# A change to a kernel

A Trainium2 kernel in raw Bass. Each change is traced through the code before it is run; then its result is given, and at the end why.

## The inputs

From the reference program:

~~~python
D_MODEL = 1024
BATCH = 1
SEQ = 1024
DEPTH = 2
DEC_BATCH = 1
DEC_SEQ = 64
PAST_LEN = 256
CHUNK = 64
MIX_W = D_MODEL
W_A = MIX_W // 2
W_B = MIX_W - W_A
HD_A = 64
N_HEADS_A = W_A // HD_A
N_KV_A = 2
N_IDX = 4
IDX_DIM = 64
MAX_TOPK = 256
HD_B = 128
N_HEADS_B = W_B // HD_B
Q_BLOCK = 128
ROPE_THETA = 10000.0
EPS = 1e-6
IDX_SCALE = (IDX_DIM ** -0.5) * (N_IDX ** -0.5)
IN_SIZES = (W_A, N_KV_A * HD_A, N_KV_A * HD_A, W_A,
            N_IDX * IDX_DIM, IDX_DIM, N_IDX,
            W_B, W_B, W_B, W_B)
IN_W = sum(IN_SIZES)
kernel_name = 'hymba_dsa_retention_stream_step'
_drawn_inputs = setup_inputs
def setup_inputs(seed: int = 0) -> dict:
    key = jax.random.key(seed)
    ks = jax.random.split(key, 16)
    f32 = jnp.float32
    D = D_MODEL
    return {
        'x_prompt': jax.random.normal(ks[0], (BATCH, SEQ, D), f32),
        'x_sample': jax.random.normal(ks[1], (DEC_BATCH, DEC_SEQ, D), f32),
        'cache_k_a': jax.random.normal(ks[2], (DEPTH, DEC_BATCH, PAST_LEN, N_KV_A, HD_A), f32),
        'cache_v_a': jax.random.normal(ks[3], (DEPTH, DEC_BATCH, PAST_LEN, N_KV_A, HD_A), f32),
        'cache_kidx_a': jax.random.normal(ks[4], (DEPTH, DEC_BATCH, PAST_LEN, IDX_DIM), f32),
        'state_s_b': 0.5 * jax.random.normal(ks[5], (DEPTH, DEC_BATCH, N_HEADS_B, HD_B, HD_B), f32),
        'c_prompt': jax.random.normal(ks[6], (BATCH, D), f32),
        'c_sample': jax.random.normal(ks[7], (DEC_BATCH, D), f32),
        'w_ada': 0.5 * (D ** -0.5) * jax.random.normal(ks[8], (DEPTH, D, 3 * D), f32),
        'b_ada': 0.02 * jax.random.normal(ks[9], (DEPTH, 3 * D), f32),
        'g_pre': 1.0 + 0.05 * jax.random.normal(ks[10], (DEPTH, D), f32),
        'w_in': (D ** -0.5) * jax.random.normal(ks[11], (DEPTH, D, IN_W), f32),
        'w_out': (MIX_W ** -0.5) * jax.random.normal(ks[12], (DEPTH, MIX_W, D), f32),
        'g_post': 1.0 + 0.05 * jax.random.normal(ks[13], (DEPTH, D), f32),
    }
def setup_inputs(seed=0):
    import zlib
    import numpy as np
    out = dict(_drawn_inputs(seed))
    spreads = {}
    factors = {}
    for name, (base, spread) in spreads.items():
        noise = np.random.default_rng([zlib.crc32(name.encode()), seed]).standard_normal(out[name].shape)
        drawn = base * np.exp(spread * noise) if base else spread * noise
        out[name] = __import__('jax').numpy.asarray(drawn.astype(out[name].dtype))
    for name, factor in factors.items():
        out[name] = (out[name] * factor).astype(out[name].dtype)
    return out
~~~

## The kernel

This version passes the check below. Parts that the changes do not touch are left out, as marked.

~~~python
from contextlib import ExitStack
import numpy as np
import concourse.bass as bass
from concourse import mybir
ALU = mybir.AluOpType
ACT = mybir.ActivationFunctionType
F32 = mybir.dt.float32
F32R = mybir.dt.float32r
BF16 = mybir.dt.bfloat16
I32 = mybir.dt.int32
P = 128
D = 1024
KT = D // P
DEPTH = 2
SEQ = 1024
DEC = 64
PAST = 256
PT_ = SEQ // P
NT = PT_ + 1
SAMPLE = PT_
CHUNK = 64
HD = 64
TURN_QUARTER = 2
QUARTERS = 4
NKV = 2
GROUP = 4
NHB = 4
TOPK = 256
TOPK_S = min(TOPK, (PAST + DEC) // 4)
EPS = 1e-6
ATT_SCALE = HD ** -0.5
# ... lines 32 to 41 left out
SAMPLE_KEYS = SEQ
KEY_BLOCKS = PT_ + PAST // P + 1
SAMPLE_BLOCK = KEY_BLOCKS - 1
NKEYS = KEY_BLOCKS * P
# ... lines 46 to 49 left out
COLUMN = {t: n for n, t in enumerate(ON_DVE + ON_ACT)}
# ... lines 51 to 55 left out
def lct(g):
    return g // (NCH * NT), g // NT % NCH, g % NT
def kind(g):
    return KIND[lct(g)[1]] if 0 <= g < STEPS else None
# ... lines 60 to 62 left out
        if kind(g) in kinds:
# ... lines 64 to 69 left out
GATES = ordinals(("gate",))
HILO = ordinals(("idx", "att"))
ROPE_STEPS = sorted(ROPE)
RET_STEPS = sorted(RET)
HILO_STEPS = sorted(HILO)
ATT_STEPS = sorted(ATT)
def blocks_of(t):
    return (0, t + 1) if t < SAMPLE else (PT_, KEY_BLOCKS - PT_)
def valid_keys(t):
    return (t + 1) * P if t < SAMPLE else PAST + DEC
def key_parts(n):
    return [(a, min(512, n - a)) for a in range(0, n, 512)]
# ... lines 82 to 132 left out
def has_cache_turn(i):
    return kind(i) in ("idx", "att") and lct(i)[2] == SAMPLE - 1
# ... lines 135 to 164 left out
ADA_QUOTA = {**{t: 4 for t in range(3, NT)},
             **{step_of(0, RET0, 1) + 2 * n: 4 for n in range(NHB * NT // 2 - 1)}}
def ada_slices(g):
    before = sum(n for k, n in ADA_QUOTA.items() if k < g)
# ... lines 169 to 193 left out
    turns, logits = ["vec"], []
# ... lines 195 to 229 left out
RAWS = 3
# ... lines 231 to 241 left out
    if kind(g) not in ("ret", "gate"):
# ... lines 243 to 261 left out
class Ring:
    def __init__(self, banks, at, full, taken):
        self.banks, self.at, self.full, self.taken = banks, at, full, taken
    def place(self, key):
        return self.at[key] % len(self.banks), self.at[key] // len(self.banks)
    def bank(self, key):
        return self.banks[self.place(key)[0]]
    def wait_free(self, eng, key):
        slot, turn = self.place(key)
        if turn:
            eng.wait_ge(self.taken[slot], turn)
    def wait_full(self, eng, key):
        slot, turn = self.place(key)
        eng.wait_ge(self.full[slot], turn + 1)
    def wait_taken(self, eng, key):
        slot, turn = self.place(key)
        eng.wait_ge(self.taken[slot], turn + 1)
    def filled(self, ins, key):
        ins.then_inc(self.full[self.place(key)[0]], 1)
    def take(self, ins, key):
        ins.then_inc(self.taken[self.place(key)[0]], 1)
class Stores:
    def __init__(self, sem):
        self.sem, self.issued = sem, 0
    def add(self, dma):
        dma.then_inc(self.sem, 16)
        self.issued += 16
    def wait(self, eng):
        if self.issued:
            eng.wait_ge(self.sem, self.issued)
def build(nc, x_prompt, x_sample, cache_k_a, cache_v_a, cache_kidx_a, state_s_b, c_prompt, c_sample,
# ... lines 293 to 296 left out
    with ExitStack() as ctx:
        def sb(name, shape, dt=F32):
            return ctx.enter_context(nc.sbuf_tensor(name, shape, dt))
        def sem(name):
            return ctx.enter_context(nc.semaphore(name))
        mixed_dram = nc.dram_tensor("mixed_dram", (NT, P, D), F32, kind="Internal").ap()
        gates_dram = nc.dram_tensor("gates_dram", (NT, P, 512), F32, kind="Internal").ap()
        x_dram = nc.dram_tensor("x_dram", (NT, P, D), F32, kind="Internal").ap()
# ... lines 305 to 309 left out
        keys_hi = sb("keys_hi", [P, NKEYS], F32R)
        keys_lo = sb("keys_lo", [P, NKEYS], F32R)
        queries = sb("queries", [P, 2, GROUP, P], F32R)
# ... lines 313 to 315 left out
        U = sb("U", [P, 6016])
        cos_b = sb("cos_b", [P, PT_, 64])
        sin_b = sb("sin_b", [P, PT_, 2, 64])
        ident = sb("ident", [P, P])
# ... lines 320 to 323 left out
        by_cos_sin = sb("by_cos_sin", [P, 640])
# ... lines 325 to 327 left out
        post_gate = sb("post_gate", [P, DEPTH, KT, 2])
# ... lines 329 to 338 left out
        minus_half = sb("minus_half", [P, 1])
        input_mean = sb("input_mean", [P, 2, 1])
# ... lines 341 to 346 stand in the diff
        qkT = U[:, 1920:2688].rearrange("p (s n) -> p s n", s=3)
        attm = U[:, 2688:2944].rearrange("p (s n) -> p s n", s=2)
        k_dec = U[:, 2944:3200].rearrange("p (s n) -> p s n", s=2)
        state = U[:, 3200:3584].rearrange("p (s n) -> p s n", s=3)
        state_in = U[:, 3584:3712]
        state_out = U[:, 3712:3968].rearrange("p (s n) -> p s n", s=2)
        found = U[:, 3968:4992].bitcast(BF16).rearrange("p (s n) -> p s n", s=2)
        above = U[:, 3968:4992]
        tested = [U[:, 5504:6016].bitcast(BF16), probsT_more[:, 0:512].bitcast(BF16)]
# ... lines 356 to 361 left out
        probs = [U[:, 0:1024], U[:, 1024:2048], U[:, 3456:4480], probs_last]
        values = U[:, 2048:2048 + 2 * KEY_BLOCKS * HD].rearrange("p (n b e) -> p n b e", n=2, e=HD)
        probsT = [part.rearrange("p (h n) -> p h n", h=2)
                  for part in (U[:, 4480:5504], *(probsT_more[:, a:a + 1024] for a in (0, 1024, 2048)))]
        out_T = U[:, 5504:5760]
        bn6 = probs_last[:, 512:548].rearrange("p (s n) -> p s n", n=6)
# ... lines 368 to 374 stand in the diff
        square_dump = rows[:, 0, :].bitcast(BF16)[:, 0:512]
        relu = [U[:, 4096:4608], U[:, 4608:5120], U[:, 5120:5632], probs_last[:, 0:512]]
        xt_slots = [U[:, 0:1024], U[:, 1024:2048], probsT_more[:, 2048:3072]]
# ... lines 378 to 380 left out
        xn_slots = [U[:, 2048:3072], U[:, 3072:4096], probsT_more[:, 0:1024]]
        mixed = [score[:, 3584:4096], score[:, 4096:4608]]
        gate_rows = [U[:, 4096:5120], probsT_more[:, 1024:2048]]
# ... lines 384 to 397 left out
        def bank(name):
            return ctx.enter_context(nc.psum_tensor(name, [P, 512], F32))
# ... lines 400 to 436 left out
        sample_summed = sem("sample_summed")
        rope_done = sem("rope_done")
# ... lines 439 to 446 stand in the diff
        logit_full = [sem(f"logit_full{n}") for n in range(RB)]
        logit_taken = [sem(f"logit_taken{n}") for n in range(RB)]
# ... lines 449 to 467 left out
        dve_done = sem("dve_done")
# ... lines 469 to 478 left out
        turns = Ring(turn_banks, TURN_AT, turn_full, turn_taken)
# ... lines 480 to 482 left out
        def turns_of(g):
            return idx_turns if kind(g) == "idx" else turns
        def ada_row(n):
# ... lines 486 to 491 stand in the diff
            return P if t < SAMPLE else DEC
        def x_slot(n):
# ... lines 494 to 504 left out
        def wait_x(eng, n):
            eng.wait_ge(x_landed[x_slot(n)], 16 * (len(x_before(n)) + 1))
# ... lines 507 to 525 left out
        def wait_keys_free(eng, g):
            n = HILO[g]
            last_use = n - n % NT - 2 if n % NT < SAMPLE else n - NT
            for m in {n - 2, last_use}:
                if m >= 0:
                    j = HILO_STEPS[m]
                    t = lct(j)[2]
# ... lines 533 to 538 stand in the diff
        block = ctx.enter_context(nc.Block())
        @block.sync
        def _(sp):
# ... lines 542 to 550 left out
            def load_raw(n):
# ... lines 552 to 554 left out
                dst = w_raw[:, n % RAWS, :]
# ... lines 556 to 564 left out
                elif KIND[c] == "att":
                    n_ = c - ATT0
                    sp.dma_start(dst[:, 0:256], src[:, 256 * n_:256 * (n_ + 1)]).then_inc(raw_landed[n % RAWS], 16)
# ... lines 568 to 595 left out
            for dst, src in ((cos_b, t_cos_b), (sin_b, t_sin_b), (causal, t_causal)):
                sp.dma_start(dst[:], src).then_inc(tables_landed, 16)
# ... lines 598 to 608 left out
            for i in range(-1, STEPS + 2):
# ... lines 610 to 619 left out
                if kind(i) in ("idx", "att"):
# ... lines 621 to 624 left out
                    if kind(i) == "idx":
                        dst = ki_prompt[l, 0, t * P:(t + 1) * P, :] if t < SAMPLE else ki_sample[l, 0]
                    else:
                        h = c - ATT0
                        dst = k_prompt[l, 0, t * P:(t + 1) * P, h, :] if t < SAMPLE else k_sample[l, 0, :, h, :]
                        blk = t if t < SAMPLE else SAMPLE_BLOCK
                        vdst = v_prompt[l, 0, t * P:(t + 1) * P, h, :] if t < SAMPLE else v_sample[l, 0, :, h, :]
                        value_stores.add(sp.dma_start(vdst, values[0:n, h, blk, :]))
# ... lines 633 to 641 stand in the diff
                          .then_inc(cache_landed, 16)
                    if kind(i + 1) == "att":
# ... lines 644 to 656 left out
                if kind(j) == "ret" and lct(j)[2] in (SAMPLE - 1, SAMPLE):
                    l, c, t = lct(j)
                    logits.wait_taken(sp, ("kv", j))
                    dst = s_prompt if t < SAMPLE else s_sample
# ... lines 661 to 700 left out
                if kind(i) == "out" and lct(i)[1] == OUT1:
# ... lines 702 to 704 left out
                    if l == DEPTH - 1:
                        dst = y_prompt[0, t * P:(t + 1) * P, :] if t < SAMPLE else y_sample[0]
                    else:
                        dst = x_dram[t] if t < SAMPLE else x_dram[t, 0:DEC, :]
# ... lines 709 to 729 left out
        def _(pe):
            def ada(bank_, grp, k, src):
                at = 32 * ((grp + k) % 4)
                nc.tensor.matmul(bank_[at:at + 32, :], silu_c[:, k, :], src, start=(k < 4), stop=(k >= 4),
                                 skip_group_check=True).then_inc(ada_used, 1)
            def ada_columns(out, row):
                for q in range(4):
                    ins = nc.tensor.matmul(out[:, 2 * q:2 * q + 2], row[:, q * P:(q + 1) * P], cols[:, 4, 0:2],
                                           start=True, stop=True, skip_group_check=True)
                return ins
            def turn(key, pieces, ring=turns):
                ring.wait_free(pe, key)
                for n, piece in enumerate(pieces):
                    ins = nc.tensor.transpose(ring.bank(key)[:, n * P:(n + 1) * P], piece, ident[:])
                ring.filled(ins, key)
# ... lines 745 to 770 left out
            def dot_keys(i, q):
# ... lines 772 to 775 left out
                ring = ring_of(g)
# ... lines 777 to 783 left out
                for h, p in heads:
                    ring.wait_free(pe, ("l", g, h, p))
# ... lines 786 to 817 left out
            def turn_back(g):
                pe.wait_ge(out_taken, out_ordinal(g) + 1)
                turn(("o", g), [out_T[:, b * P:(b + 1) * P] for b in (0, 1)])
# ... lines 821 to 829 stand in the diff
                if dots_at(g + 1, q):
                    dot_keys(g + 1, q)
                if kind(g) == "ret" and q == 1:
                    turns.wait_taken(pe, ("q", g))
                    qk = qkT[:, RET[g] % 3, :]
                    logits.wait_free(pe, ("att", g))
                    logits.filled(nc.tensor.matmul(logits.bank(("att", g))[:, 0:P], qk[:, P:2 * P], qk[:, 0:P],
                                                   start=True, stop=True), ("att", g))
# ... lines 838 to 849 left out
            def late(g):
# ... lines 851 to 855 left out
                logits.wait_taken(pe, ("att", g))
                ins = nc.tensor.matmul(out_bank[:, 0:P], attm[:, r % 2, :], rows[:, ROPE[g] % 4, 256:384],
                                       start=True, stop=(t == 0))
                if t:
                    if t == SAMPLE:
                        pe.wait_ge(state_landed, 16 * (r // NT + 1))
                        before = state_in
                    else:
                        logits.wait_taken(pe, ("kv", g - 1))
                        before = state[:, r % 3, :]
# ... lines 866 to 893 left out
            def turn_group(n):
                grp = FIRST_GROUPS[n]
                pe.wait_ge(ada_rows_ready, n + 1)
                ada_columns(out_bank[:, 8 * grp:8 * grp + 8], ada_rows[grp]).then_inc(ada_turned, 1)
# ... lines 898 to 906 left out
            for i in range(-1, STEPS + 2):
                for q in range(QUARTERS):
                    if i + 1 < STEPS:
                        project(i + 1, q)
                    if q == (2 if kind(i + 1) == "idx" else 1):
                        for a in ada_slices(i + 1):
                            pe.wait_ge(more_landed[a % ADA_SLOTS], 16 * (a // ADA_SLOTS + 1))
                        for a in ada_slices(i + 1):
                            l, grp, k = ADA_LATER[a]
                            if k == 0 and a:
                                pe.wait_ge(ada_copied, a // KT)
# ... lines 918 to 926 stand in the diff
                        late(i - 2)
                    if q == QUARTERS - 1 and mixed_turn(i):
                        l, t = mixed_turn(i)
                        for u in (0, 1):
                            pe.wait_ge(mixed_landed[u], 16 * (l * NT + t + 1))
                            turn(("mix", l, t, u), [mixed[u][:, b * P:(b + 1) * P] for b in range(4)])
                    middle(i - 1, q)
                    if q == TURN_QUARTER and kind(i) in ("idx", "ret", "att"):
                        pe.wait_ge(rope_done, ROPE[i] + 1)
                        src = turned[:, ROPE[i] % 2, :]
                        turn(("q", i), [src[:, 0:P], src[:, P:2 * P]] +
                             ([] if kind(i) == "ret" else
                              [src[:, 256:384]]), turns_of(i))
                    if q == TURN_QUARTER and has_cache_turn(i):
                        n = sum(1 for k in range(i + 1) if has_cache_turn(k))
                        pe.wait_ge(cache_landed, 32 * n)
                        turn(("cache", i), [cache_rows[:, b].rearrange("p s e -> p (s e)") for b in range(2)])
                for l, t in hidden_turns(i):
                    turn_hidden(l, t)
                if gate_spread(i):
                    l, s = gate_spread(i)
# ... lines 948 to 959 stand in the diff
                act.dma_start(dst[:], src).then_inc(rows_landed, 16)
            r = 0
# ... lines 962 to 977 left out
            def square(src, total, signal, value, dump):
                if squared:
                    act.wait_ge(*squared[-1])
                nc.scalar.activation(dump, src, ACT.Square, scale=D ** -0.5, accum_out=total).then_inc(signal, 1)
                squared.append((signal, value))
            def split_weights(s):
# ... lines 984 to 991 left out
                nc.scalar.activation(w_hi[:, s % WS, 0:w], w_raw[:, n % RAWS, 0:w], ACT.Copy).then_inc(w_hi_ready, 1)
            def split_hidden(l, t):
                if l:
                    act.wait_ge(proj_done, step_of(l - 1, OUT1, t) + 1)
                for u in (0, 1):
                    turns.wait_taken(act, ("h", l, t, u))
                    nc.scalar.activation(high_half(t, u), by_slice(xn(l, t)[:, u * 512:(u + 1) * 512], t),
                                         ACT.Copy).then_inc(h_hi_ready, 1)
            def take_projection(g):
# ... lines 1001 to 1003 left out
                if kind(g - 1) == "idx" and kind(g) == "ret":
                    act.wait_ge(proj_taken, g)
                if t == SAMPLE:
                    w = WIDTH[c]
# ... lines 1008 to 1013 stand in the diff
                    ro = ROPE[g]
                    if ro >= 4:
# ... lines 1016 to 1018 left out
                    dst = rows[:, ro % 4, :]
                if kind(g) == "idx":
# ... lines 1021 to 1026 left out
                elif kind(g) == "ret":
# ... lines 1028 to 1034 left out
                    nc.scalar.activation(dst[:, 0:384], src[:, 0:384], ACT.Copy).then_inc(proj_taken, 1)
                elif kind(g) == "gate":
                    n = GATES[g]
                    before = sum(1 for k in GATES if k < g and lct(k)[2] % 2 == t % 2)
                    if before:
                        act.wait_ge(gate_stored[t % 2], 16 * before)
                    nc.scalar.activation(gate_a[:, t % 2, :], src[:], ACT.Silu).then_inc(proj_taken, 1)
                elif kind(g) == "att":
                    blk = t if t < SAMPLE else SAMPLE_BLOCK
                    nc.scalar.activation(values[:, c - ATT0, blk, :], src[:, 320:384], ACT.Copy)
                    nc.scalar.activation(dst[:, 0:320], src[:, 0:320], ACT.Copy).then_inc(proj_taken, 1)
                else:
                    half = c - OUT0
                    if half == 0:
                        dst = y0[:, t, :]
                        if t == 0:
                            act.wait_ge(neg_ready, (ATT[g - 3] + 1) * GROUP)
                    else:
                        dst = y1[t % 2]
                        if t >= 2:
                            act.wait_ge(x_new, l * NT + t - 1)
                    if g == STEPS - 1:
                        square(src[:], squares[:, t, 0, half:half + 1], last_squared, 1, square_dump)
                        nc.scalar.activation(dst, src[:], ACT.Copy).then_inc(proj_taken, 1)
# ... lines 1059 to 1067 left out
            def take_turn(g):
                ring = turns_of(g)
                ring.wait_full(act, ("q", g))
                src = ring.bank(("q", g))
                if kind(g) == "ret":
# ... lines 1073 to 1075 left out
                    turns.take(nc.scalar.activation(qkT[:, r % 3, :], src[:, 0:256], ACT.Copy), ("q", g))
                    t = lct(g)[2]
                    which, h = 3 if t == SAMPLE else 2, lct(g)[1] - RET0
                    if r >= 2:
                        logits.wait_full(act, ("kv", RET_STEPS[r - 2]))
# ... lines 1081 to 1102 stand in the diff
                    key = ("p", g, h, p)
                    u = PART_AT[g, p]
# ... lines 1105 to 1107 left out
                    turns.take(nc.scalar.activation(probsT[2 * (u % 2) + h // 2][:, h % 2, 0:m], turns.bank(key)[:, 0:m],
                                                    ACT.Copy), key)
            def copy_out(g):
# ... lines 1111 to 1113 left out
                nc.scalar.activation(out_T[:], out_bank[:, 0:256], ACT.Copy).then_inc(out_taken, 1)
            def middle(g, q):
# ... lines 1116 to 1131 left out
                if n is not None:
# ... lines 1133 to 1137 left out
                    nc.scalar.activation(probs[n % 4][:, 0:w], probs[n % 4][:, 0:w], ACT.Exp,
                                         bias=neg_max[:, n % 4:n % 4 + 1], scale=ATT_SCALE,
                                         accum_out=row_sum[:, ATT[g] % 3, h:h + 1]).then_inc(probs_ready, 1)
            def test_bit(g):
                l, b = lct(g)[0], tested_bit(g)
                for t in ON_ACT:
# ... lines 1144 to 1151 left out
                    elif n == 1:
                        turns.wait_full(act, ("ada", EARLY_GROUPS[-1]))
                    col = COLUMN[t]
                    nc.scalar.activation(tested[n % 2][:, 0:valid_keys(t)], scores(t)[:, 0:valid_keys(t)], ACT.Sign,
                                         bias=cand[:, col:col + 1].bitcast(F32) if b else 0.0, scale=-1.0,
                                         accum_out=cnt[:, col:col + 1]).then_inc(tested_act, 1)
# ... lines 1158 to 1166 left out
            def copy_group(n):
                grp = FIRST_GROUPS[n]
                act.wait_ge(ada_used, KT * (n + 1))
                nc.scalar.activation(ada_rows[grp], ada_banks[grp][:], ACT.Copy).then_inc(ada_rows_ready, 1)
            def split_half(u):
                turns.wait_taken(act, ("h", 0, 0, u))
                nc.scalar.activation(high_half(0, u), by_slice(xn(0, 0)[:, u * 512:(u + 1) * 512], 0),
                                     ACT.Copy).then_inc(h_hi_ready, 1)
# ... lines 1175 to 1191 left out
            for i in range(-1, STEPS + 2):
                if i < 0:
                    split_hidden(0, 1)
# ... lines 1195 to 1201 stand in the diff
                        late(i - 2)
                        if 0 <= i < STEPS and tested_bit(i) is not None:
                            test_bit(i)
                    if q == QUARTERS - 1 and mixed_turn(i):
                        l, t = mixed_turn(i)
                        act.wait_ge(proj_done, step_of(l, OUT0 - 1, t) + 1)
                        for u in (0, 1):
                            key = ("mix", l, t, u)
                            turns.wait_full(act, key)
                            nc.scalar.activation(high_half(t, u), by_slice(turns.bank(key)[:], t),
                                                 ACT.Copy).then_inc(mix_hi_ready, 1)
# ... lines 1213 to 1224 left out
                if i + 1 < STEPS and ada_group(i + 1) is not None:
# ... lines 1226 to 1229 left out
                    if n:
                        turns.wait_full(act, ("ada", n - 1))
                    nc.scalar.activation(ada_row(n), spare[:], ACT.Copy).then_inc(ada_copied, 1)
# ... lines 1233 to 1260 left out
        def _(pool):
            def lower_weights(s):
# ... lines 1263 to 1266 left out
                nc.gpsimd.tensor_tensor(w_lo[:, s % WS, 0:w], w_raw[:, n % RAWS, 0:w],
                                        w_hi[:, s % WS, 0:w].bitcast(F32), ALU.subtract).then_inc(w_lo_ready, 1)
            def lower_hidden(l, t):
                for u in (0, 1):
# ... lines 1271 to 1276 stand in the diff
                n = roots[0]
                pool.wait_ge(means_ready, n + 1)
                nc.gpsimd.tensor_tensor(rstd[:, n % 2, lo:hi], means[:, n % 2, lo:hi],
                                        minus_half[:].to_broadcast([P, hi - lo]), ALU.pow).then_inc(rstd_ready, 1)
# ... lines 1281 to 1293 left out
            def input_diagonal(l, t):
# ... lines 1295 to 1297 left out
                nc.gpsimd.tensor_scalar(input_mean[:, s, :], q[:, 0:1], q[:, 1:2], EPS, ALU.add,
                                        ALU.add).then_inc(input_summed, 1)
# ... lines 1300 to 1329 left out
            for i in range(-1, STEPS + 2):
# ... lines 1331 to 1347 left out
                for s in late_slices(i + 1):
                    lower_weights(s)
# ... lines 1350 to 1355 stand in the diff
                if roots_ret(i - 1) is not None:
                    gate_retained(roots_ret(i - 1))
        @block.vector
        def _(dve):
            done = [0]
            last = [None]
            def do(ins):
                ins.then_inc(dve_done, 1)
                done[0] += 1
                last[0] = (dve_done, done[0])
                return done[0]
            def signal(ins, sem_, value):
                ins.then_inc(sem_, 1)
                last[0] = (sem_, value)
            def take(ring, ins, key):
                ring.take(ins, key)
                slot, turn = ring.place(key)
                last[0] = (ring.taken[slot], turn + 1)
            def fence():
                if last[0] is not None:
                    dve.wait_ge(*last[0])
# ... lines 1377 to 1392 left out
            def rope(g):
                l, c, t = lct(g)
                ro = ROPE[g]
                heads, half = (2, 64) if kind(g) == "ret" else (5, 32)
                w = heads * 2 * half
                at = t if t < SAMPLE else PAST // P
                cs = cos_b[:, at, 0:64:64 // half].unsqueeze(1).to_broadcast([P, heads * 2, half])
                sn = sin_b[:, at, :, 0:64:64 // half].unsqueeze(1).to_broadcast([P, heads, 2, half])
                src = rows[:, ro % 4, 0:w]
                if kind(g) == "idx":
                    src = proj[g % 2][:, 0:w]
# ... lines 1404 to 1409 stand in the diff
                                           src.rearrange("p (h n) -> p h n", n=half), cs, ALU.mult))
                ins = nc.vector.tensor_tensor(by_sin[:, 0:w].rearrange("p (h s n) -> p h s n", s=2, n=half),
                                              src.rearrange("p (h s n) -> p h s n", s=2, n=half)[:, :, ::-1, :], sn,
                                              ALU.mult)
                if kind(g) == "idx":
                    signal(ins, proj_taken, g + 1)
                else:
                    do(ins)
                if ro >= 2:
                    turns_of(ROPE_STEPS[ro - 2]).wait_full(dve, ("q", ROPE_STEPS[ro - 2]))
                    if keys_stored_before(g):
                        dve.wait_ge(key_stored[ro % 2], keys_stored_before(g))
                fence()
                if kind(g) != "ret":
                    do(nc.vector.tensor_tensor(turned[:, ro % 2, 320:384], by_cos[:, 256:320], by_sin[:, 256:320],
# ... lines 1425 to 1448 stand in the diff
                parts = key_parts(valid_keys(t))
                for h, p in dots_at(g + 1, q):
# ... lines 1451 to 1454 left out
                    src, acc = relu[n % RELUS][:, 0:m], dst[:, a:a + m]
                    if h == 0:
                        fence()
                        ins = nc.vector.tensor_scalar(acc, src, w, None, ALU.mult)
                    else:
                        dve.wait_ge(relu_used, weighed[p])
                        ins = nc.vector.scalar_tensor_tensor(acc, src, w, acc, ALU.mult, ALU.add)
# ... lines 1462 to 1498 left out
            def settle_bit(g):
# ... lines 1500 to 1502 left out
                for t in ON_ACT:
                    at, most = slice(COLUMN[t], COLUMN[t] + 1), float(valid_keys(t) - 2 * TOPK)
# ... lines 1505 to 1509 left out
                for t in ON_ACT:
                    at = slice(COLUMN[t], COLUMN[t] + 1)
                    if b == 0:
                        ins = nc.vector.tensor_scalar(cand[:, at], rej[:, at], 1 << 30, None, ALU.bitwise_xor)
                    else:
                        ins = nc.vector.scalar_tensor_tensor(cand[:, at], rej[:, at], bit >> 1, cand[:, at],
                                                             ALU.bitwise_xor, ALU.bitwise_xor)
                    signal(ins, bit_settled, tests_before(l, b, t) + 1)
            def settle_value(t):
                n = valid_keys(t)
                s, at = scores(t)[:, 0:n], cand[:, COLUMN[t]:COLUMN[t] + 1].bitcast(F32)
# ... lines 1521 to 1534 left out
            def finish_mask(t, sample_step):
                j = COLUMN[t]
                n = valid_keys(t)
                s, at = scores(t)[:, 0:n], cand[:, j:j + 1].bitcast(F32)
# ... lines 1539 to 1555 left out
            def retain(g):
# ... lines 1557 to 1562 left out
                logits.wait_full(dve, ("att", g))
                take(logits, nc.vector.scalar_tensor_tensor(attm[:, r % 2, :], logits.bank(("att", g))[:, 0:P],
                                                            cols[:, 1, h:h + 1], causal[:], ALU.mult, ALU.mult),
                     ("att", g))
# ... lines 1567 to 1570 left out
                else:
                    if t == SAMPLE:
                        dve.wait_ge(state_landed, 16 * (r // NT + 1))
                        before, keep = state_in, gamma ** DEC
                    else:
                        logits.wait_taken(dve, ("kv", g - 1))
                        before, keep = state[:, r % 3, :], gamma ** P
# ... lines 1578 to 1583 left out
                    ins = nc.vector.scalar_tensor_tensor(after, before, keep, kv, ALU.mult, ALU.add)
# ... lines 1585 to 1618 left out
            def finish_attention(g):
# ... lines 1620 to 1626 left out
                dst = att_out[:, n % 2, :]
# ... lines 1628 to 1685 left out
            def both(ap):
                return ap.to_broadcast([P, KT, 2])
            def modulate(l, src, a, what, dst):
                sums = src[:, 2 * a:2 * a + 2 * KT].rearrange("p (k s) -> p k s", s=2)
                return nc.vector.tensor_tensor(dst[:, l], sums, both(column(l, 0)[:, what * KT:(what + 1) * KT, :]), ALU.add)
            def modulate_group(n):
                l, grp = ADA_GROUPS[n]
                what, k = grp // 2, grp % 2 * 4
                key = ("ada", n)
# ... lines 1695 to 1702 stand in the diff
                    if ada_group(i) == len(ADA_GROUPS) - 1:
                        fence()
                        do(nc.vector.scalar_tensor_tensor(pre_scale[:, 1], pre_scale[:, 1], 1.0, both(column(1, 1)),
                                                          ALU.add, ALU.mult))
                        do(nc.vector.tensor_tensor(post_gate[:, 0], post_gate[:, 0], both(column(0, 2)), ALU.mult))
                        signal(nc.vector.tensor_tensor(post_gate[:, 1], post_gate[:, 1], both(column(1, 2)), ALU.mult),
# ... lines 1709 to 1715 left out
            def modulate_half(u):
                k = slice(4 * u, 4 * u + 4)
                dve.wait_ge(ada_turned, 2 * u + 2)
                for what, dst in ((0, pre_shift), (1, pre_scale)):
                    at = 16 * what + 8 * u
                    bias = column(0, 0)[:, what * KT + 4 * u:what * KT + 4 * u + 4, :].to_broadcast([P, 4, 2])
                    ins = nc.vector.tensor_tensor(dst[:, 0, k, :],
# ... lines 1723 to 1738 left out
            for i in range(-1, STEPS + 2):
# ... lines 1740 to 1755 left out
                half = len(passes_here) // 2
                if 0 <= j < STEPS and tested_bit(j) is not None:
                    settle_bit(j)
                for q in range(QUARTERS):
                    if q == 0 and kind(i) in ("idx", "ret", "att"):
                        rope(i)
                    if q == 0:
                        for n in kept + passes_here[:half]:
                            count_pass(n)
                    if q == 0 and last_residual(i):
                        add_residual(lct(i)[0] - 1, SAMPLE, unit)
# ... lines 1767 to 1772 stand in the diff
                        retain(j)
                    if kind(j) == "att":
                        row_maxima(j, q)
                    if att_step(i, q, BACK_SLOT) is not None:
# ... lines 1777 to 1786 stand in the diff
                    take_group(i)
                behind = passes_here[half:]
# ... lines 1789 to 1851 left out
~~~

## The check

Each version is built for the chip and then run in the instruction-level simulator with its race detector on. The run must end, and the outputs must be finite and agree with the reference within bounds. A version can fail by a data race, a semaphore race, a deadlock, NaN or inf, wrong values, a read of memory that it has not written, or a refusal by the build. The simulator fills memory that was never written with NaN and refuses most reads of bytes that still belong to an earlier tile.

## Change 1, to the kernel above

~~~diff
--- before.py
+++ after.py
@@ -341,6 +341,7 @@
         input_root = sb("input_root", [P, 2, 1])
         means = sb("means", [P, 2, 3])
         rstd = sb("rstd", [P, 2, 3])
+        ada_sums = sb("ada_sums", [P, 4, 2])
         squares = sb("squares", [P, NT + XLAG, 2, 2])
         o_raw = U[:, 0:768].rearrange("p (s n) -> p s n", s=6)
         gate_b = U[:, 768:1920].rearrange("p (s n) -> p s n", s=9)
@@ -368,7 +369,9 @@
         mean_var = probs_last[:, 548:560].rearrange("p (s n) -> p s n", n=2)
         by_cos, by_sin = by_cos_sin[:, 0:320], by_cos_sin[:, 320:640]
         sample_low = by_cos_sin[0:DEC, 0:512]
+        raw_turn = by_cos_sin[:, 0:384]
         cache_rows = U[:, 5760:6016].rearrange("p (b c e) -> p b c e", b=2, c=2)
+        cache_turn = U[:, 5760:6016]
         vec_rows = U[:, 5632:5760]
         gate_in = score[:, 2560:3072].rearrange("p (s n) -> p s n", s=2)
         att_out = score[:, 3072:3584].rearrange("p (s n) -> p s n", s=2)
@@ -439,8 +442,12 @@
         index_weights_ready = sem("index_weights_ready")
         turn_full = [sem(f"turn_full{n}") for n in range(RB)]
         turn_taken = [sem(f"turn_taken{n}") for n in range(RB)]
-        high_turned = sem("high_turned")
-        high_cached = sem("high_cached")
+        queries_high = sem("queries_high")
+        queries_split = sem("queries_split")
+        keys_high = sem("keys_high")
+        keys_split = sem("keys_split")
+        cache_high = sem("cache_high")
+        cache_split = sem("cache_split")
         first_quarter = sem("first_quarter")
         idx_turned = sem("idx_turned")
         idx_turn_taken = sem("idx_turn_taken")
@@ -486,6 +493,10 @@
             return ada_row_idx if n in EARLY_GROUPS else ada_row_ret
         def ring_of(g):
             return att_logits if kind(g) == "att" else logits
+        def cache_ordinal(g):
+            return sum(1 for k in range(g + 1) if has_cache_turn(k))
+        def splits_before(g):
+            return sum(1 for k in HILO if k < g)
         def hidden_half(l, t, u):
             return 2 * (l * NT + t) + u
         def tokens(t):
@@ -533,6 +544,11 @@
                     if kind(j) == "att" or t in SEARCHED:
                         held = valid_keys(t) if kind(j) == "idx" else blocks_of(t)[1] * P
                         ring_of(j).wait_full(eng, ("l", j, 3, len(key_parts(held)) - 1))
+        def wait_cache_free(eng, g):
+            if HILO[g] >= NT:
+                j = HILO_STEPS[HILO[g] - NT + 1]
+                n = valid_keys(SAMPLE) if kind(j) == "idx" else blocks_of(SAMPLE)[1] * P
+                ring_of(j).wait_full(eng, ("l", j, 3, len(key_parts(n)) - 1))
         def raw_value(n):
             return 16 * sum(2 if RAW[m][0] == "w" and KIND[RAW[m][1] // KT % NCH] == "att" else 1
                             for m in range(n % RAWS, n + 1, RAWS))
@@ -633,9 +649,8 @@
                     key_stores[ROPE[i] % 2].add(sp.dma_start(dst, src[0:n, :]))
                 if kind(i + 1) in ("idx", "att") and lct(i + 1)[2] == 2:
                     l, c, t = lct(i + 1)
-                    before = [k for k in range(i + 1) if has_cache_turn(k)]
-                    if before:
-                        turns.wait_full(sp, ("cache", before[-1]))
+                    if cache_ordinal(i):
+                        sp.wait_ge(cache_split, cache_ordinal(i))
                     src = cache_kidx_a[l, 0] if kind(i + 1) == "idx" else cache_k_a[l, 0, :, c - ATT0, :]
                     for copy in (0, 1):
                         sp.dma_start(cache_rows[:, :, copy, :], src.rearrange("(b p) e -> p b e", p=P))\
@@ -821,9 +836,10 @@
             def middle(g, q):
                 t = lct(g)[2]
                 if q == 0 and (kind(g) == "idx" and t in SEARCHED or kind(g) == "att"):
-                    turns_of(g).wait_taken(pe, ("q", g))
+                    pe.wait_ge(queries_split, HILO[g] + 1)
+                    pe.wait_ge(keys_split, HILO[g] + 1)
                     if t == SAMPLE:
-                        turns.wait_taken(pe, ("cache", g - 1))
+                        pe.wait_ge(cache_split, cache_ordinal(g))
                 values_first = q == QUARTERS - 1
                 if att_head(g + 1, q, TURN_SLOT) is not None and not values_first:
                     turn_probs(att_head(g + 1, q, TURN_SLOT), False)
@@ -918,9 +934,8 @@
                             ada(spare, grp, k, ada_more[:, a % ADA_SLOTS, :])
                     if q == group_quarter(i) and 0 <= i < STEPS and ada_group(i) is not None:
                         n = ada_group(i)
-                        turns.wait_free(pe, ("ada", n))
                         pe.wait_ge(ada_copied, n + 1)
-                        turns.filled(ada_columns(turns.bank(("ada", n))[:, 0:8], ada_row(n)), ("ada", n))
+                        turn(("ada", n), [ada_row(n)[:, b * P:(b + 1) * P] for b in range(4)])
                     if i == -1 and q == 1:
                         turn_hidden(0, 1)
                     if q == 0:
@@ -948,12 +963,7 @@
                     pe.wait_ge(mods_ready, 1)
                     for u in (0, 1):
                         key = ("gg", l, s, u)
-                        turns.wait_free(pe, key)
-                        for b in range(4):
-                            col = post_gate[:, l, 4 * u + b, s:s + 1].to_broadcast([P, P])
-                            ins = nc.tensor.matmul(turns.bank(key)[:, b * P:(b + 1) * P], col, ident[:],
-                                                   start=True, stop=True)
-                        turns.filled(ins, key)
+                        turn(key, [post_gate[:, l, 4 * u + b, s:s + 1].to_broadcast([P, P]) for b in range(4)])
         @block.scalar
         def _(act):
             for dst, src in ((ident, t_ident), (cols, t_cols)):
@@ -1008,6 +1018,9 @@
                     if g // NT:
                         act.wait_ge(sample_summed, g // NT)
                     act.wait_ge(rope_done, sum(1 for k in ROPE if k < g))
+                    if splits_before(g):
+                        act.wait_ge(queries_split, splits_before(g))
+                        act.wait_ge(keys_split, splits_before(g))
                     nc.scalar.activation(sample_low[:, 0:w], src[DEC:P, 0:w], ACT.Copy).then_inc(low_copied, 1)
                     act.wait_ge(sample_summed, g // NT + 1)
                 if kind(g) in ("idx", "ret", "att"):
@@ -1081,22 +1094,22 @@
                     nc.scalar.activation(k_dec[:, r % 2, :], turned[:, ROPE[g] % 2, P:2 * P], ACT.Copy,
                                          scale=cols[:, which, h:h + 1]).then_inc(k_dec_ready, 1)
                     return
-                t = lct(g)[2]
-                blk = t if t < SAMPLE else SAMPLE_BLOCK
+                n = HILO[g]
+                if n:
+                    act.wait_ge(queries_split, n)
+                    act.wait_ge(keys_split, n)
+                ring.take(nc.scalar.activation(raw_turn, src[:, 0:384], ACT.Copy), ("q", g))
+                ring.wait_taken(act, ("q", g))
                 wait_keys_free(act, g)
                 for half in (0, 1):
                     at = slice(HD * half, HD * half + HD)
-                    nc.scalar.activation(queries[at, HILO[g] % 2, half::2, :],
-                                         src[at, 0:256].rearrange("p (h n) -> p h n", n=P), ACT.Copy)
-                nc.scalar.activation(keys_hi[:, blk * P:(blk + 1) * P], src[:, 256:384], ACT.Copy).then_inc(high_turned, 1)
+                    ins = nc.scalar.activation(queries[at, n % 2, half::2, :],
+                                               raw_turn[at, 0:256].rearrange("p (h n) -> p h n", n=P), ACT.Copy)
+                ins.then_inc(queries_high, 1)
             def take_cache(g):
                 turns.wait_full(act, ("cache", g))
-                if HILO[g] >= NT:
-                    j = HILO_STEPS[HILO[g] - NT + 1]
-                    n = valid_keys(SAMPLE) if kind(j) == "idx" else blocks_of(SAMPLE)[1] * P
-                    ring_of(j).wait_full(act, ("l", j, 3, len(key_parts(n)) - 1))
-                nc.scalar.activation(keys_hi[:, SAMPLE_KEYS:SAMPLE_KEYS + PAST],
-                                     turns.bank(("cache", g))[:, 0:PAST], ACT.Copy).then_inc(high_cached, 1)
+                turns.take(nc.scalar.activation(cache_turn, turns.bank(("cache", g))[:, 0:PAST], ACT.Copy),
+                           ("cache", g))
             def take_probs(n):
                 g, h = head(n)
                 for p, (a, m) in enumerate(att_parts(g)):
@@ -1195,7 +1208,7 @@
                 if early_slice(i + 1) is not None:
                     split_weights(early_slice(i + 1))
                 for q in range(QUARTERS):
-                    if q == 2:
+                    if q == 1:
                         for s in late_slices(i + 1):
                             split_weights(s)
                     if q == 0:
@@ -1271,6 +1284,25 @@
                     pool.wait_ge(h_hi_ready, hidden_half(l, t, u) + 1)
                     nc.gpsimd.tensor_tensor(low_half(t, u), by_slice(xn(l, t)[:, u * 512:(u + 1) * 512], t),
                                             high_half(t, u).bitcast(F32), ALU.subtract).then_inc(h_lo_ready, 1)
+            def split_keys(g):
+                n, t = HILO[g], lct(g)[2]
+                blk = t if t < SAMPLE else SAMPLE_BLOCK
+                at = slice(blk * P, (blk + 1) * P)
+                turns_of(g).wait_taken(pool, ("q", g))
+                wait_keys_free(pool, g)
+                nc.gpsimd.tensor_copy(keys_hi[:, at], raw_turn[:, 256:384]).then_inc(keys_high, 1)
+                pool.wait_ge(keys_high, n + 1)
+                nc.gpsimd.tensor_tensor(keys_lo[:, at], raw_turn[:, 256:384], keys_hi[:, at].bitcast(F32),
+                                        ALU.subtract).then_inc(keys_split, 1)
+            def split_cache(g):
+                n = cache_ordinal(g)
+                at = slice(SAMPLE_KEYS, SAMPLE_KEYS + PAST)
+                turns.wait_taken(pool, ("cache", g))
+                wait_cache_free(pool, g)
+                nc.gpsimd.tensor_copy(keys_hi[:, at], cache_turn).then_inc(cache_high, 1)
+                pool.wait_ge(cache_high, n)
+                nc.gpsimd.tensor_tensor(keys_lo[:, at], cache_turn, keys_hi[:, at].bitcast(F32),
+                                        ALU.subtract).then_inc(cache_split, 1)
             roots = [0]
             ret_units = []
             def take_roots(lo, hi):
@@ -1350,6 +1382,10 @@
                 for l, t in hidden_turns(i - 1):
                     if l == 0 and i >= 0:
                         lower_hidden(l, t)
+                if kind(i) in ("idx", "att"):
+                    split_keys(i)
+                if has_cache_turn(i):
+                    split_cache(i)
                 if roots_ret(i) is not None:
                     ret_units.append(roots[0])
                     take_roots(0, 3)
@@ -1404,6 +1440,9 @@
                     dve.wait_ge(index_weights_ready, l * NT + t + 1)
                 else:
                     dve.wait_ge(proj_taken, g + 1)
+                if splits_before(g):
+                    dve.wait_ge(queries_split, splits_before(g))
+                    dve.wait_ge(keys_split, splits_before(g))
                 if ro:
                     dve.wait_ge(rope_done, ro)
                 do(nc.vector.tensor_tensor(by_cos[:, 0:w].rearrange("p (h n) -> p h n", n=half),
@@ -1425,24 +1464,17 @@
                                                ALU.add))
                 signal(nc.vector.tensor_tensor(turned[:, ro % 2, 0:w], by_cos[:, 0:w], by_sin[:, 0:w], ALU.add),
                        rope_done, ro + 1)
-            def lower_turned(g):
-                ring, t = turns_of(g), lct(g)[2]
-                blk = t if t < SAMPLE else SAMPLE_BLOCK
-                at = slice(blk * P, (blk + 1) * P)
-                src = ring.bank(("q", g))
-                dve.wait_ge(high_turned, HILO[g] + 1)
+            def lower_queries(g):
+                n = HILO[g]
+                dve.wait_ge(queries_high, n + 1)
                 for half in (0, 1):
                     have, other = (slice(HD * h, HD * h + HD) for h in (half, 1 - half))
-                    do(nc.vector.tensor_tensor(queries[other, HILO[g] % 2, half::2, :],
-                                               src[have, 0:256].rearrange("p (h n) -> p h n", n=P),
-                                               queries[have, HILO[g] % 2, half::2, :].bitcast(F32), ALU.subtract))
-                take(ring, nc.vector.tensor_tensor(keys_lo[:, at], src[:, 256:384], keys_hi[:, at].bitcast(F32),
-                                                   ALU.subtract), ("q", g))
-            def lower_cache(g):
-                at = slice(SAMPLE_KEYS, SAMPLE_KEYS + PAST)
-                dve.wait_ge(high_cached, sum(1 for k in range(g + 1) if has_cache_turn(k)))
-                take(turns, nc.vector.tensor_tensor(keys_lo[:, at], turns.bank(("cache", g))[:, 0:PAST],
-                                                    keys_hi[:, at].bitcast(F32), ALU.subtract), ("cache", g))
+                    ins = nc.vector.tensor_tensor(queries[other, n % 2, half::2, :],
+                                                  raw_turn[have, 0:256].rearrange("p (h n) -> p h n", n=P),
+                                                  queries[have, n % 2, half::2, :].bitcast(F32), ALU.subtract)
+                    if half == 0:
+                        do(ins)
+                signal(ins, queries_split, n + 1)
             def weigh_relus(g, q):
                 t = lct(g)[2]
                 dst = scores(t)
@@ -1695,8 +1727,12 @@
                 dst = (pre_shift, pre_scale, post_gate)[what][:, l, k:k + 4, :]
                 bias = column(l, 0)[:, what * KT + k:what * KT + k + 4, :].to_broadcast([P, 4, 2])
                 turns.wait_full(dve, key)
-                take(turns, nc.vector.tensor_tensor(dst, turns.bank(key)[:, 0:8].rearrange("p (k s) -> p k s", s=2),
-                                                    bias, ALU.add), key)
+                fence()
+                take(turns, nc.vector.tensor_reduce(
+                    ada_sums[:], turns.bank(key)[:].rearrange("p (k g n) -> p k n g", g=4, n=32)[:, :, 0:2, :],
+                    mybir.AxisListType.X, ALU.add), key)
+                fence()
+                do(nc.vector.tensor_tensor(dst, ada_sums[:], bias, ALU.add))
             def take_group(i):
                 if 0 <= i < STEPS and ada_group(i) is not None:
                     modulate_group(ada_group(i))
@@ -1767,6 +1803,8 @@
                     if i >= 0 and kind(i) == "idx" and q < 2:
                         for l, t in hidden_turns(i - 1):
                             take_hidden(l, t, (q,))
+                    if q == TURN_QUARTER and kind(i) == "idx":
+                        lower_queries(i)
                     if kind(j) == "idx":
                         weigh_relus(j, q)
                     if kind(j) == "ret" and q == 1:
@@ -1777,10 +1815,8 @@
                         finish_attention(att_step(i, q, BACK_SLOT))
                     if q == 2 and kind(i - 2) == "ret":
                         measure_retained(i - 2)
-                    if q == TURN_QUARTER and kind(i) in ("idx", "att"):
-                        lower_turned(i)
-                    if q == TURN_QUARTER and has_cache_turn(i):
-                        lower_cache(i)
+                if kind(i) == "att":
+                    lower_queries(i)
                 if mixed_turn(i):
                     lower_mixed(*mixed_turn(i))
                 if kind(i) == "idx":
~~~

### Trace

Step 1. The diff in order.
- `ada_sums` [P,4,2] F32 is new, 32 bytes per partition.
- `raw_turn` = `by_cos_sin[:, 0:384]`; it overlaps all of `by_cos`, columns 0:64 of `by_sin`, and `sample_low`. `cache_turn` = `U[:, 5760:6016]`, the same bytes as `cache_rows`.
- Two semaphores go; `queries_high/split`, `keys_high/split` and `cache_high/split` come.
- Helpers `cache_ordinal`, `splits_before` and `wait_cache_free` are added.
- SP's cache reload and PE's `middle` wait on split semaphores.
- "ada" becomes four transposes plus a DVE reduction; "gg" becomes transposes.
- ACT: new waits before `sample_low`, `take_turn` copies PSUM to `raw_turn`, `take_cache` copies to `cache_turn`, late `split_weights` moves from q 2 to q 1.
- Pool: `split_keys` and `split_cache` are added.
- DVE: `rope` waits on splits; `lower_queries` replaces `lower_turned` and `lower_cache`.

Step 2. `raw_turn` against rope. Can ACT overwrite `by_cos` while rope reads it? `take_turn(g)` waits `("q", g)` full. PE fills it after `pe.wait_ge(rope_done, ROPE[g] + 1)`, signalled by the last add over `by_cos` and `by_sin`. VectorE is strict FIFO, and the earlier add into `turned[:, ro % 2, 320:384]` is what PE already depends on through the same signal. In reverse, the next rope waits `queries_split` and `keys_split` at `splits_before(g)`. First trips: g=0 has no wait; g=1 waits 1 and 1; g=9, the first ret step when idx fills one column, waits 9 and 9. The readers have finished.

Step 3. `raw_turn` against `sample_low`. ACT at g=8 waits 8 and 8, which covers steps 0 to 7, then writes. It then waits `sample_summed` before going on, so a later `raw_turn` write comes after the sum. `take_turn` itself waits n and n, so the former contents are dead. The copy to `raw_turn` is followed by `ring.wait_taken(act, ("q", g))`, a completion wait, before ACT rereads it.

Step 4. Ring counts. The "q" take moves from DVE to ACT, still once per key. Turn k+1 of a slot cannot fill until `wait_free` sees k takes, so increments from different engines stay ordered. Each new semaphore has one incrementing engine: queries_high ACT, queries_split DVE, and the keys and cache pairs Pool.

Step 5. Queries. ACT writes high halves at partitions 0:64 for heads 0::2 and 64:128 for heads 1::2, and signals on the second write. DVE reads `raw_turn[have]` and `queries[have]`, both starting at the same partition, 0 or 64, so the two SBUF inputs share a quadrant. It writes `other`, which is disjoint from both inputs. `wait_keys_free(act, g)` precedes the high writes and covers slot reuse of n-2; DVE follows through `queries_high`. PE waits `queries_split` at HILO+1.

Step 6. Keys. Pool waits the take and `wait_keys_free`, copies SBUF to `keys_hi`, waits `keys_high` at n+1, subtracts into `keys_lo`, and signals. That wait satisfies the Trainium skill's GPSIMD warning that consecutive Pool instructions are no barrier. No operand is PSUM. For g=3, `keys_split` ≥ 4 covers blocks 0 to 3, including unsearched steps. Output in F32R from Pool already appears for `w_lo`; the subtraction uses the stored high value, so the pair sums to the source.

Step 7. Cache. PE transposes `cache_rows`, ACT waits full and overwrites those bytes, and Pool waits taken. At g=7 the ordinal is 1, giving `cache_high` 1 then `cache_split` 1. PE at g=8 waits `cache_ordinal(8)` = 1. SP's next load, for att t=2, waits 1 as well, so the DMA cannot overtake Pool's reads. `keys_hi` columns 1024:1280 are freed by `wait_cache_free` with the removed ACT condition.

Step 8. Another user of those bytes is `tested[0]` = `U[:, 5504:6016]`, up to 1024 bf16 values per partition. Can ACT test while Pool still reads `cache_turn` from step 7? Sample dots come in `middle(8, …)`, after `cache_split`; a test issued after ACT takes those logits is ordered. The schedule of `tested_bit` and the first-bit waits are left out (1144 to 1151). This is a residual risk, with no printed line showing a failure.

Step 9. "ada". Each band is 32 rows at `32*((grp + k) % 4)`, each written by k<4 with start and then k≥4. Transposing gives column b*128+32g+r. The view `(k g n) -> p k n g` sliced 0:2 is [P,4,2,4], and X reduces it to [P,4,2], which matches `ada_sums`. It sums rows 32g+s, the sum `cols[:, 4, 0:2]` must select for streams 0 and 1; that table is unprinted. All 128 rows of the row buffer were already contracted, so they are finite. There is one PSUM input on DVE. The fence after `take` orders the reduce before the add; the next group's leading fence orders the add before `ada_sums` is rewritten. The final group's later fence covers dst before `mods_ready`.

Step 10. "gg". Formerly out[m,n] = Σ col[k]·ident[k,n] = col[n]. A transpose of the broadcast gives in[n,m] = col[n], the same values, F32 to F32, 4×128 columns in one bank.

Step 11. Deadlock through DVE order. `lower_queries(i)` for idx now precedes `weigh_relus(j, 2)`. ACT may need relu slots before `take_turn(i)`. There are four relu slots; at t=7 there are two parts × four heads = 8 relus over the step, and q 0 and q 1 are already weighed. Up to four in q 2 go through without DVE. The exact `dots_at` table is left out. For att the call follows all quarters, and ACT waits on it only in `take_projection(i+1)` for the sample, or in the next `take_turn` or rope. `project(i+1, 3)` must finish before that projection, which places it late, though the call line is omitted.

Step 12. Deadlock through Pool. Pool iteration i runs `lower_weights(late i+1)` before `split_keys(i)`. ACT now issues those splits at q 1, ahead of `take_turn(i)` at q 2, so Pool's order agrees with ACT's. `lower_hidden` of `hidden_turns(i-1)` follows DVE's `take_hidden` at q 0 and 1. `rope(i+1)` then waits for Pool's iteration i, which needs nothing printed from iteration i+1. The waits inside `split_weights` are left out.

Step 13. Weighing. Every printed new reader has a closing wait and no printed cycle appears. The riskiest new access is `raw_turn` over the rope scratch, closed by `dve.wait_ge(keys_split, splits_before(g))` with its `queries_split` twin. What remains is the unseen timing of `tested[0]` and the omitted ACT call positions, a race or a hang at worst. The forecast is a pass.

Verdict before the run: it passes the check (chance of passing: 73 in 100).

### Result

The version passed the check. It also gave the right result on a Trainium2 chip.

## Why change 1 passed

A near version failed with a data race:

~~~text
RaceCondition: Single-core race (core 0)
WRITE(by_cos_sin) without proper synchronization with prior op READ(by_cos_sin) which is DVE instruction #35, but this WRITE is only synchronized with DVE instructions through #34.
Prior Instruction I-17681 : DVE TensorTensor wait:S[queries_high]>=1 out=[dt.float32r@queries_set+65536:[[1024, 64], [256, 2], [1, 128]]] in=[dt.float32@by_cos_sin_set:[[640, 64], [1, 256]], dt.float32@queries_set:[[1024, 64], [256, 2], [1, 128]]] op=AluOpType.subtract  update:S[dve_done]++1
[cut]
~~~

From that version to this one:

~~~diff
--- before.py
+++ after.py
@@ -1442,4 +1442,5 @@
                     dve.wait_ge(proj_taken, g + 1)
                 if splits_before(g):
+                    dve.wait_ge(queries_split, splits_before(g))
                     dve.wait_ge(keys_split, splits_before(g))
                 if ro:
~~~

The tightest spot is the reuse of `by_cos_sin`. `raw_turn = by_cos_sin[:, 0:384]` covers all of `by_cos`, and rope's first write goes there. Before that write three engines read `raw_turn`: ACT for the high queries, DVE in `lower_queries`, and Pool in `split_keys`.

`dve.wait_ge(queries_split, splits_before(g))` closes the DVE readers. `signal(ins, queries_split, n + 1)` sits on the second subtract, behind the first. It closes ACT's reads too, since `lower_queries` waits on `queries_high`. `dve.wait_ge(keys_split, splits_before(g))` closes Pool's.

The near version lacked only the `queries_split` wait. Its message names a READ by a DVE subtract that waits on `queries_high`, reads `by_cos_sin` from its base and updates `dve_done`. That is the `half == 0` subtract with `do(ins)`. The WRITE was synchronized only through DVE #34, one short of #35. The writer is not named; it is likely rope's multiply into `by_cos`. `keys_split` comes from Pool and says nothing of the same step's DVE subtracts, and `rope_done` at `ro` marks an earlier DVE add.

The deciding rule comes from the message: a DVE write after an earlier DVE instruction's read of the same bytes still needs a wait or an explicit drain that covers the reader. The Trainium skill's Vector engine page measures only a same-engine read-after-write, so the near version's effect on a chip is open (not run there).

The trace in hindsight. Step 2 decided it: it pairs rope's write with both split waits, and the near run confirms that `queries_split` is needed. Step 11 is false in "ACT waits on it only in take_projection(i+1) for the sample, or in the next take_turn or rope": rope's waits are on DVE. Step 13 puts `keys_split` first and `queries_split` as its "twin"; for the race the near run shows, `queries_split` is the closing line. Steps 8, 11 and 12 rested on left-out lines: the `tested_bit` timing, `dots_at`, and where ACT calls `take_turn` and `take_projection`. Step 9 inferred the unprinted `cols[:, 4, 0:2]` table. The pass settles these doubts for this version, with no race, hang or wrong value.

To carry over. When a change stages data in scratch that another routine overwrites, list every reader by engine and match each to a wait before the first overwrite, including readers on the writer's own engine. A semaphore from one reader (`keys_split`, Pool) does not cover a reader on another engine (`queries_split`, DVE) unless the signalling engine had waited for that reader first.
